# A change to a kernel

A Trainium2 kernel in raw Bass. Each change is traced through the code before it is run; then its result is given, and at the end why.

## The inputs

From the reference program:

~~~python
D_MODEL = 1024
BATCH = 1
SEQ = 1024
DEPTH = 2
N_MIXERS = 2
N_LRU_LAYERS = (DEPTH + N_MIXERS - 1) // N_MIXERS
N_RWKV_LAYERS = DEPTH // N_MIXERS
D_RNN = 1280
LRU_BLOCKS = 10
LRU_BLOCK = D_RNN // LRU_BLOCKS
CONV_WIDTH = 4
LRU_C = 8.0
LRU_MIN_RAD = 0.9
LRU_MAX_RAD = 0.999
RW_HEAD = 64
RW_HEADS = D_MODEL // RW_HEAD
LORA_DECAY = 64
LORA_AAA = 64
LORA_MV = 32
LORA_GATE = 160
N_SHIFT_MIX = 6
RW_GN_EPS = 64e-5
D_FF = ((8 * D_MODEL // 3 + 255) // 256) * 256
D_PLE = 256
RMS_EPS = 1e-6
_first_inputs = first_inputs
_narrow_inputs = first_inputs
DEPTH_2 = 1
CONV_WIDTH_2 = D_MODEL
CONV_SIZE = 31
SSM_WIDTH = D_MODEL // 2
SSM_GROUP = 16
SSM_GROUPS = SSM_WIDTH // SSM_GROUP
SSM_STATE = 64
DT_MIN = 0.001
DT_MAX = 0.1
LN_EPS = 1e-5
IN_SPLITS = (2 * CONV_WIDTH_2, CONV_WIDTH_2, SSM_WIDTH, SSM_WIDTH, D_MODEL, D_MODEL)
IN_WIDTH = sum(IN_SPLITS)
IN_OFFSETS = [int(v) for v in np.cumsum(IN_SPLITS)[:-1]]
_drawn_inputs = setup_inputs
def setup_inputs(seed=0):
    out = dict(first_inputs(seed))
    for name, value in second_inputs(seed + 1).items():
        if name != "x":
            out[name + "_2"] = value
    return out
def setup_inputs(seed=0):
    import zlib
    import numpy as np
    out = dict(_drawn_inputs(seed))
    spreads = {}
    factors = {'conv_b_2': 5.302,
     'conv_ln_gain_2': 3.648,
     'conv_ln_bias_2': 8.0,
     'ssm_lambda_re_2': 64.0,
     'ssm_lambda_im_2': 40.872,
     'ssm_log_dt_2': 44.208,
     'ssm_b_re_2': 57.296,
     'ssm_b_im_2': 58.672,
     'ssm_c_re_2': 58.928,
     'ssm_c_im_2': 56.64,
     'b_ssm_glu_2': 61.1,
     'post_norm_gain_2': 3.592}
    for name, (base, spread) in spreads.items():
        noise = np.random.default_rng([zlib.crc32(name.encode()), seed]).standard_normal(out[name].shape)
        drawn = base * np.exp(spread * noise) if base else spread * noise
        out[name] = jnp.asarray(drawn.astype(out[name].dtype))
    for name, factor in factors.items():
        out[name] = (out[name] * factor).astype(out[name].dtype)
    return out
~~~

## The kernel

This version passes the check below. Parts that the changes do not touch are left out, as marked.

~~~python
import numpy as np
import concourse.bass as bass
from concourse import mybir
from contextlib import ExitStack
P = 128
T = 1024
HALF = 512
D = 1024
DT = D // P
RNN = 1280
RT = RNN // P
FF = 2816
# ... lines 13 to 20 left out
CHUNK = 64
# ... lines 22 to 49 left out
    def passed(self, n):
        self.base += n
# ... lines 52 to 58 left out
def build(nc, A, out, stop=None, start=None):
# ... lines 60 to 63 left out
    with ctx:
# ... lines 65 to 125 left out
        def after(name, n):
            s = sig(name)
            return s.sem, s.at(n)
        def tick(name, by=1):
            return sig(name).sem, by
        def passed(counts):
            for name, n in counts.items():
                sig(name).passed(n)
# ... lines 134 to 144 left out
        class Flow:
# ... lines 146 to 192 left out
            def hi(self, act, upto):
                while self.next_hi <= min(upto, len(self.strips) - 1):
# ... lines 195 to 200 left out
                    act.activation(self.slot(whi, n), self.raw[n], ACT.Copy).then_inc(*tick("w_hi"))
# ... lines 202 to 212 left out
            def half(self, turn, h):
                return ps[self.bank_of[turn]][:, h, :]
# ... lines 215 to 218 left out
            def out(self, turn):
                return tick(f"ps_out_{self.bank_of[turn]}")
            def enter(self, pe, turn):
                if self.nth[turn] > 0:
                    pe.wait_ge(*self.free(turn))
# ... lines 224 to 249 left out
            def passed(self):
                n, j = len(self.strips), len(self.loads)
                passed({"w_in_0": 16 * ((j + 1) // 2), "w_in_1": 16 * (j // 2), "w_hi": n, "w_lo": n, "w_mm": n})
                passed({f"ps_out_{a}": n for a, n in enumerate(self.uses)})
# ... lines 254 to 311 left out
        class Fast:
# ... lines 313 to 330 left out
            def load(self, sp, q, k):
# ... lines 332 to 336 left out
                src = self.source[q][k // 2][:, :, (k % 2) * half * P:(k % 2 + 1) * half * P]
                sp.dma_start(self.block(2 + k, half), src.rearrange("m p n -> p m n")).then_inc(*tick(f"q_in_{k}", 16))
# ... lines 339 to 402 left out
            def passed(self):
                n = len(self.units)
                passed({f"q_in_{k}": 16 * n for k in range(4)})
                passed({"q_sum": 4 * n, "q_x": n, "q_p": n, "q_u": n, "q_c22": 2 * n, "q_7a": n})
        class FastOperand:
# ... lines 408 to 426 left out
            def high(self, act, i, j):
                act.wait_ge(*{0: after("n_raw", j + 1), 1: after("n_raw", 2 * j + 5), 4: after("n_raw", 2 * j + 6),
                              2: after("n_t", j + 1), 3: after("n_t", 2 * j + 6)}[i])
                act.activation(self.hx[i][:, j, :], self.lr[i][:, j, :], ACT.Copy).then_inc(*tick("n_hi"))
            def high_whole(self, act, i):
                act.wait_ge(*after("n_t", 16 if i == 6 else 20))
                act.activation(self.hx[i][:, :, :], self.lr[i][:, :, :], ACT.Copy).then_inc(*tick("n_hi"))
# ... lines 434 to 496 left out
            def passed(self):
                passed({"n_sq": DT, "n_sum": DT - 1, "n_raw": 12, "n_t": 20, "n_hi": 22, "n_lo": 12, "n_late": 4,
                        "n_norm": 1, "n_rms": 1})
        class LateOperand(FastOperand):
# ... lines 501 to 506 left out
            def high(self, act, i, j):
                act.wait_ge(*{0: after("n_raw", j + 1), 1: after("n_raw", j + 5), 2: after("n_t", j + 1)}[i])
                act.activation(self.hx[i][:, j, :], self.lr[i][:, j, :], ACT.Copy).then_inc(*tick("n_hi"))
            def high_whole(self, act, i):
                act.wait_ge(*(after("n_raw", 12) if i == 4 else after("n_t", {5: 8, 3: 12, 6: 16}[i])))
                act.activation(self.hx[i][:, :, :], self.lr[i][:, :, :], ACT.Copy).then_inc(*tick("n_hi"))
# ... lines 513 to 543 left out
            def passed(self):
                passed({"n_sq": DT, "n_sum": DT - 1, "n_raw": 12, "n_t": 16, "n_hi": 16, "n_lo": 12, "n_late": 4,
                        "n_norm": 1, "n_rms": 1})
        HX = dram("ffn_x", [len(FAST_GROUPS), 7, P, 4, HALF])
        class FastFeed:
# ... lines 549 to 584 left out
            def emit(self, block, tail, ahead=3):
# ... lines 586 to 651 left out
                def _(act):
# ... lines 653 to 664 left out
                    def high(v, i):
                        act.wait_ge(*after(f"x7_in_{i}", 16 * v))
                        act.activation(part(hx, v, i), part(lr, v, i), ACT.Copy).then_inc(*tick("x7_hi"))
# ... lines 668 to 724 left out
                    act.activation(ph, p, ACT.Copy).then_inc(*tick("p_hi"))
# ... lines 726 to 873 left out
            def passed(self):
                n, out = self.inner, self.count - self.inner
                passed({"p_in": 16, "p_hi": 1, "p_lo": 1, "gate_act": DT, "ple_done": DT, "q_g": 2 * n, "q_silu": 2 * n,
                        "q_v": n, "q_h": 2 * n, "q_t": 4 * n, "hx_g": 32 * n, "hx_e": 16 * n, "hx_s": 16 * n,
                        "q_c11": out, "q_efree": out, "q_sfree": out, "x7_hi": 21, "x7_lo": 21})
                passed({f"x7_in_{i}": 48 for i in range(7)})
# ... lines 880 to 906 left out
            def passed(self):
                passed({"tail_sq": DT, "tail_sum": DT - 1, "tail_mean": 1, "tail_r": 1})
        R_, G_ = (dram(f"rwd_{n}", [DT, P, T]) for n in "rg")
        PAIRS = T // (2 * CHUNK)
# ... lines 911 to 923 left out
        class SsmPrepare:
# ... lines 925 to 986 left out
            def states_out_of(self, act, c):
# ... lines 988 to 991 left out
                act.activation(self.two[:, :, :].rearrange("p z n -> p (z n)"), W.flat(turn), ACT.Copy).then_inc(*W.out(turn))
# ... lines 993 to 1158 left out
            def passed(self):
                passed({"sp_in": 48, "sp_dt": 1, "sp_angle": 1, "sp_mag": 1, "sp_sin": 2, "sp_chain": self.chain.n, "sp_rot": 1})
                passed({n: SU for n in ("sp_va", "sp_bt_mm", "sp_cq", "sp_gd_mm", "sp_gd")})
                passed({n: 16 * SU for n in ("sp_bt_out", "sp_cq_out", "sp_rot_out", "sp_gd_out")})
                passed({"h_kept": 16 * DT})
# ... lines 1164 to 1188 left out
        class TimeMixIn:
# ... lines 1190 to 1250 left out
            def emit(self, block, last_read):
# ... lines 1252 to 1274 left out
                def _(sp):
# ... lines 1276 to 1285 left out
                    def store(m):
# ... lines 1287 to 1289 left out
                        for i, (name, j) in enumerate((("ks", 0), ("aa", 2), ("rr", 1), ("ab", 3))):
                            sp.wait_ge(*after("op_q", 4 * m + i + 1))
                            if m >= DT - 2:
                                sp.dma_start(scan.ops[:, m, j, :], L[name](z)[:, 0:2 * CHUNK]).then_inc(*tick("scan_in_b", 16))
# ... lines 1294 to 1296 left out
                    def scan_first():
                        sp.wait_ge(*after("w_mm", at["k", DT - 1] + 1))
                        for t, name in ((scan.mask, "scan_mask"), (scan.level, "scan_level"), (scan.first, "scan_first")):
                            sp.dma_start(t[:, :, :], A[name]).then_inc(*tick("sc_const", 16))
                        sp.dma_start(scan.eye[:, :], A["scan_ident"]).then_inc(*tick("sc_const", 16))
# ... lines 1302 to 1308 left out
                        sp.dma_start(scan.ops[:, DT - 2:DT, 4, :], QD[0, :, DT - 2:DT, 4, :]).then_inc(*tick("scan_in_b", 16))
# ... lines 1310 to 1388 left out
                def _(act):
                    def x_high(z, k, src):
                        act.wait_ge(*x_free(z, k))
                        act.activation(xh[:, k, :], src, ACT.Copy).then_inc(*tick("tm_hi"))
# ... lines 1393 to 1409 left out
                    def moved(j):
# ... lines 1411 to 1414 left out
                        act.activation(qt[:, LEAD1:LEAD1 + T], W.flat(W.turn_of[n]), ACT.Copy).then_inc(*W.out(W.turn_of[n]))
                        W.hi(act, n + 3)
                    def hidden(j):
# ... lines 1418 to 1424 left out
                        act.activation(hid[j][0], p, ACT.Copy).then_inc(*tick("lora_hi"))
                    def put(key, turn, dst):
# ... lines 1427 to 1429 left out
                        act.wait_ge(*after("w_mm", at[key] + 1))
                        act.activation(stage[j % 3], W.flat(turn), ACT.Copy).then_inc(*W.out(turn))
                        act.wait_ge(*W.freed(turn))
                        act.dma_start(dst, in_pairs(stage[j % 3])).then_inc(*tick(f"tm_out_{j % 3}", 16))
                    def put_gate(j):
# ... lines 1435 to 1438 left out
                        act.activation(g_stage[:, j % 3, :], W.flat(turn), ACT.Copy).then_inc(*W.out(turn))
                        act.wait_ge(*W.freed(turn))
                        act.dma_start(in_pairs(G_[j, :, :]), in_pairs(g_stage[:, j % 3, :])).then_inc(*tick(f"tm_g_out_{j % 3}", 16))
                    def key_out(m):
# ... lines 1443 to 1450 left out
                        act.activation(L["ks"](z), W.flat(turn), ACT.Copy).then_inc(*W.out(turn))
# ... lines 1452 to 1468 left out
                    def powers(m):
# ... lines 1470 to 1473 left out
                        act.activation(pex[:, z, :, 1:1 + CHUNK], by_chunk(L["ss"](z)), ACT.Exp, scale=-DECAY).then_inc(*tick("op_p"))
                        act.wait_ge(*after("op_p", m + 1))
                        act.activation(L["ss"](z), L["ss"](z), ACT.Exp, scale=DECAY).then_inc(*tick("op_pi"))
                        act.activation(pc[:, m, :], pex[:, z, :, CHUNK], ACT.Copy).then_inc(*tick("op_pc"))
# ... lines 1478 to 1544 left out
                def _(dve):
                    def low(z, k, src):
                        dve.wait_ge(*after("tm_hi", DT * z + k + 1))
                        dve.tensor_tensor(xl[:, k, :], src, xh[:, k, :].bitcast(fp32), ALU.subtract).then_inc(*tick("tm_lo"))
# ... lines 1549 to 1604 left out
                    def finish(m):
# ... lines 1606 to 1618 left out
                        dve.tensor_tensor(by_chunk(rr), by_chunk(rr), pex[:, z, :, 1:1 + CHUNK], ALU.mult).then_inc(*tick("op_q"))
# ... lines 1620 to 1655 left out
                    dve.memset(reset[:, 0:T:CHUNK], 0.0).then_inc(*tick("op_consts"))
# ... lines 1657 to 1667 left out
            def passed(self):
                n = len(self.stored)
                passed({f"tm_out_{s}": 16 * ((n - s + 2) // 3) for s in range(3)})
                passed({"tm_x": DT, "tm_hi": 4 * DT, "tm_lo": 4 * DT, "mx_t": 3 * DT, "mx_x": 3 * DT, "x_free": 3 * (DT - 1),
                        "lora_act": 3, "lora_hi": 3, "lora_lo": 3, "w_scaled": 6, "tm_lead": 1, "op_consts": 3, "mu1": 2,
                        "op_q": 4 * DT, "g_mm": 6})
                passed({n: DT for n in ("sa_mm", "op_sq", "op_ab", "op_s", "op_p", "op_pi", "op_pc", "op_k2", "op_rk", "op_n2", "op_rksum",
                                        "op_log", "op_root", "op_kk", "op_b")})
                passed({f"op_{n}_in_{z}": 16 * DT // 2 for n in "rv" for z in range(2)})
                passed({f"tm_g_out_{s}": 16 * ((DT - s + 2) // 3) for s in range(3)})
                passed({f"op_out_{n}_{z}": 16 * DT // 2 for n in ("rr", "ks", "aa", "ab", "vv") for z in range(2)})
        @stage
        def first_layer():
            PART = (5, 5)
            with ExitStack() as c:
# ... lines 1683 to 1690 left out
                raw = at("hawk_y", [P, RT - 1, T], fp32, 72)
# ... lines 1692 to 1759 left out
                with nc.Block() as block:
# ... lines 1761 to 1824 left out
                    def _(act):
# ... lines 1826 to 1838 left out
                        def y_high(n):
# ... lines 1840 to 1842 left out
                            act.activation(ys[n][0], raw_y[n], ACT.Copy).then_inc(*tick("y_hi"))
# ... lines 1844 to 2059 left out
        def rwkv_scan(QD, pc, o, room):
            NC = T // CHUNK
            PAIRS = NC // 2
            LEVELS = 5
            RING = 4
            smask, slevel, sfirst, seye, ops, rt = room.mask, room.level, room.first, room.eye, room.ops, room.rt
            G, BK, UV, XX, Gx, NT, Wt = room.G, room.BK, room.UV, room.XX, room.Gx, room.NT, room.Wt
            AV, WA, S, grown, ys = room.AV, room.WA, room.S, room.grown, room.ys
            bank = [ps[b // 2][:, b % 2, :] for b in range(8)]
# ... lines 2069 to 2074 stand in the diff
                return t.unsqueeze(1).to_broadcast([P, DT, CHUNK])
            turn, incs = {}, []
            def claim(key, by=1):
                turn[key] = len(incs)
                incs.append(by)
            def claim_score(n):
                for h in range(2):
                    for e in range(2):
# ... lines 2083 to 2094 stand in the diff
                claim(("ys", n))
# ... lines 2096 to 2105 stand in the diff
                    for n in (n0, n0 + 1):
                        claim(("U", n), 2)
                        claim_state(n)
# ... lines 2109 to 2121 stand in the diff
                return sum(incs[t % RING:t:RING])
            def enter(pe, key):
                t = turn[key]
                if t >= RING:
                    pe.wait_ge(*after(f"ring_{t % RING}", used(t)))
            def out(key):
                return tick(f"ring_{turn[key] % RING}")
            def gone(key):
                t = turn[key]
                return after(f"ring_{t % RING}", used(t) + incs[t])
            def order(n, l):
                return 10 * (n // 2) + 2 * l + n % 2
            with nc.Block() as block:
                @block.sync
                def _(sp):
                    def load(p):
                        for h in range(2):
                            sp.wait_ge(*(after("pe_time", 4 * p) if h == 0 else after("pe_W", order(2 * p - 1, 0) + 1)))
                            sp.dma_start(ops[:, 4 * h:4 * h + 4, :, :].rearrange("p m j t -> p (m j t)"),
                                         QD[p, :, 4 * h:4 * h + 4, :, :].rearrange("p m j t -> p (m j t)"))\
                              .then_inc(*tick(f"ops_in_{h}", 16))
                    def load_rt(p):
                        if p >= 1:
                            sp.wait_ge(*after("pe_y", 2 * p))
# ... lines 2146 to 2148 left out
                    for p in range(PAIRS):
                        if p + 1 < PAIRS:
# ... lines 2151 to 2157 left out
                def _(pe):
                    def score(n):
                        x = ops[:, :, :, (n % 2) * CHUNK:(n % 2 + 1) * CHUNK]
                        for h in range(2):
# ... lines 2162 to 2165 left out
                            for e in range(2):
                                enter(pe, ("score", n, h, e))
                            for m in range(4 * h, 4 * h + 4):
                                for z, src in enumerate((BT, KT)):
                                    for e in range(2):
                                        r = half(e if z == 0 else 1 - e)
                                        mm = pe.matmul(four[place(("score", n, h, e))][r, m - 4 * h, :].rearrange("p (j t) -> p j t", j=2),
                                                       x[half(e), m, src, :], x[half(e), m, AT:RTS + 1, :],
                                                       start=True, stop=True)
                            mm.then_inc(*tick("pe_score"))
                    def raw(n):
                        x = ops[:, :, :, (n % 2) * CHUNK:(n % 2 + 1) * CHUNK]
                        for e in range(2):
                            enter(pe, ("raw", n, e))
                        for m in range(DT):
                            for z, (w, y) in enumerate(((BT, AT), (AT, BT))):
                                for e in range(2):
                                    r = half(e if z == 0 else 1 - e)
# ... lines 2184 to 2208 stand in the diff
                        else:
                            pe.wait_ge(*after("sc_XX", 2 * order(n, l - 1) + 2))
                        pe.wait_ge(*after("sc_NT", order(n, l) + 1))
                    def w_tile(n, l, m):
                        a = n % 2
                        for e in range(2):
                            mm = pe.matmul(eight[2 * a][half(e), m, :], NT[half(1 - e), a, (5 * (n // 2) + l) % 3, m, :],
# ... lines 2216 to 2222 left out
                    def w_beside_u(n, l, k):
# ... lines 2224 to 2230 left out
                        u.then_inc(*tick("pe_U"))
                    def x_step(n, l):
                        a = n % 2
                        pe.wait_ge(*after("sc_W", order(n, l) + 1))
                        for m in range(DT):
                            for e in range(2):
                                x, w = XX[half(e), n % 4, e, m, :], Wt[half(e), a, m, :]
                                mm = pe.matmul(eight[2 * a + e][half(e), m, :], w, x, start=True, stop=True)
                                if l < LEVELS - 1:
                                    mm = pe.matmul(eight[2 * a + e][half(1 - e), m, :], x, w, start=True, stop=True)
                        mm.then_inc(*tick("pe_XX"))
# ... lines 2242 to 2248 stand in the diff
                        for m in range(DT):
                            for e in range(2):
                                pe.matmul(eight[place(("WA", n))][half(e), m, :], UV[half(e), n % 4, e, m, :],
                                          XX[half(e), n % 4, e, m, :], start=True, stop=True)
                            for e in range(2):
                                mm = pe.matmul(eight[place(("AV", n))][half(e), m, :], G[half(1 - e), n % 4, e, m, 0:CHUNK],
                                               UV[half(1 - e), n % 4, e, m, :], start=True, stop=True)
                        mm.then_inc(*tick("pe_last"))
                    def u_ready(n):
                        pe.wait_ge(*gone(("AV", n)))
                        pe.wait_ge(*after("sc_S", n + 1))
                        enter(pe, ("U", n))
                    def u_tile(n, m):
                        a = n % 2
                        for e in range(2):
                            pe.matmul(eight[place(("U", n))][half(e), m, :], XX[half(e), n % 4, e, m, :], AV[half(e), a, m, :],
                                      start=True, stop=False)
                        for e in range(2):
                            mm = pe.matmul(eight[place(("U", n))][half(e), m, :], WA[half(e), a, m, :], S[half(e), a, m, :],
                                           start=False, stop=True)
                        return mm
                    def u_step(n):
                        u_ready(n)
                        for m in range(DT):
                            mm = u_tile(n, m)
                        mm.then_inc(*tick("pe_U"))
# ... lines 2275 to 2280 stand in the diff
                                mm = pe.matmul(eight[place(("S", n))][half(e), m, :], BK[:, n % 4, e, m, :], UV[:, n % 4, e, m, :],
                                               start=True, stop=True)
                        mm.then_inc(*tick("pe_S"))
                        enter(pe, ("yu", n))
                        for m in range(DT):
                            for e in range(2):
                                mm = pe.matmul(eight[place(("yu", n))][half(e), m, :], UV[:, n % 4, e, m, :],
                                               G[:, n % 4, e, m, CHUNK:2 * CHUNK], start=True, stop=True)
                        enter(pe, ("ys", n))
                        pe.wait_ge(*after("rt_in", 16 * (n // 2 + 1)))
                        for m in range(DT):
                            for e in range(2):
                                mm = pe.matmul(eight[place(("ys", n))][half(e), m, :], S[half(e), a, m, :], rt[half(e), m, a * CHUNK:(a + 1) * CHUNK],
                                               start=True, stop=True)
                        mm.then_inc(*tick("pe_y"))
# ... lines 2296 to 2302 stand in the diff
                        def w_both(l):
                            if inner:
                                for n in pair:
                                    w_step(n, l)
                        def x_both(l):
                            if inner:
                                for n in pair:
                                    x_step(n, l)
                        for z in range(2):
                            if inner and before:
                                w_step(pair[0], z)
                                w_beside_u(pair[1], z, n0 + z)
# ... lines 2315 to 2321 left out
                        w_both(2)
                        if ahead:
                            score(n1)
                        x_both(2)
                        if ahead:
# ... lines 2327 to 2333 stand in the diff
                        w_both(4)
                        if ahead:
# ... lines 2336 to 2363 stand in the diff
                        if n >= 2:
                            act.wait_ge(*after("pe_U", n - 1))
                        act.activation(WA[:, a, :, :], eight[place(("WA", n))], ACT.Copy).then_inc(*out(("WA", n)))
                        act.activation(AV[:, a, :, :], eight[place(("AV", n))], ACT.Copy).then_inc(*out(("AV", n)))
                    def u_out(n):
                        act.wait_ge(*after("pe_U", n + 1))
                        act.activation(UV[half(1), n % 4, 1, :, :], eight[place(("U", n))][half(1), :, :], ACT.Copy)\
                           .then_inc(*out(("U", n)))
                    def y_out(n):
                        act.wait_ge(*after("pe_y", n + 1))
                        if n >= 1:
                            act.wait_ge(*gone(("yu", n - 1)))
# ... lines 2376 to 2382 stand in the diff
                        pair, n0, n1 = (2 * p, 2 * p + 1), 2 * p - 2, 2 * p + 2
                        inner, before, ahead = p < PAIRS, p > 0, p < PAIRS - 1
                        def w_both(l):
                            if inner:
                                for n in pair:
# ... lines 2388 to 2390 left out
                            if before:
                                u_out(n0 + z)
                                y_out(n0 + z)
                        w_both(2)
                        if ahead:
# ... lines 2396 to 2409 stand in the diff
                        for e in range(2):
                            pl.wait_ge(*gone(("raw", n, e)))
                            pl.tensor_tensor(XX[:, n % 4, e, :, :], XX[:, n % 4, e, :, :], by_m(seye[:, :]), ALU.add)\
                              .then_inc(*tick("sc_eye_added"))
                    def level(n, l):
                        k = 5 * (n // 2) + l
                        if k >= 3:
                            pl.wait_ge(*after("pe_W", order(n, l - 3) + 1 if l >= 3 else order(n - 2, l + 2) + 1))
# ... lines 2418 to 2424 stand in the diff
                        if p == 0:
                            for n in pair:
                                eye(n)
                                ready(n)
                                level(n, 0)
                            for l in (1, 2):
                                for n in pair:
                                    level(n, l)
                        for l in (3, 4):
                            for n in pair:
                                level(n, l)
                        if p < PAIRS - 1:
                            for n in (n1, n1 + 1):
# ... lines 2438 to 2440 left out
                            for l in (1, 2):
                                for n in (n1, n1 + 1):
                                    level(n, l)
                @block.vector
                def _(dve):
                    def score_out(n):
                        for h in range(2):
                            dve.wait_ge(*after("pe_score", 2 * n + h + 1))
                            if n >= 4 and h == 0:
                                dve.wait_ge(*after("pe_y", n - 3))
# ... lines 2451 to 2454 left out
                    def raw_out(n):
                        dve.wait_ge(*after("pe_raw", n + 1))
                        if n >= 4:
                            dve.wait_ge(*after("pe_U", n - 3))
                        for e in range(2):
                            dve.tensor_tensor(XX[:, n % 4, e, :, :], eight[place(("raw", n, e))], by_m(sfirst[:, e, :]), ALU.mult)\
                               .then_inc(*out(("raw", n, e)))
# ... lines 2462 to 2472 left out
                    def u_out(n):
                        dve.wait_ge(*after("pe_U", n + 1))
                        dve.tensor_copy(UV[half(0), n % 4, 0, :, :], eight[place(("U", n))][half(0), :, :]).then_inc(*out(("U", n)))
                    def state_out(n):
                        a = n % 2
                        dve.wait_ge(*after("pe_S", n + 1))
                        dve.wait_ge(*after("sc_S", n + 1))
                        dve.tensor_tensor(grown[:, :, :], eight[place(("S", n))], S[:, a, :, :], ALU.add).then_inc(*out(("S", n)))
                        dve.wait_ge(*gone(("S", n)))
                        if n >= 1:
                            dve.wait_ge(*after("pe_y", n))
                        dve.tensor_tensor(S[:, 1 - a, :, :], grown[:, :, :], pc[:, :, n:n + 1].to_broadcast([P, DT, HEAD]), ALU.mult)\
                           .then_inc(*tick("sc_S"))
                    def y_out(n):
                        dve.wait_ge(*after("pe_y", n + 1))
                        dve.wait_ge(*gone(("ys", n)))
# ... lines 2489 to 2491 left out
                    dve.wait_ge(*after("sc_const", 64))
# ... lines 2493 to 2495 left out
                    for p in range(PAIRS + 1):
                        pair, n0, n1 = (2 * p, 2 * p + 1), 2 * p - 2, 2 * p + 2
                        inner, before, ahead = p < PAIRS, p > 0, p < PAIRS - 1
# ... lines 2499 to 2509 left out
                        if ahead:
                            score_out(n1)
                        x_both(2)
                        if ahead:
                            raw_out(n1)
                        x_both(3)
                        if ahead:
                            score_out(n1 + 1)
                            raw_out(n1 + 1)
                        x_both(4)
            passed({"sc_const": 64, "scan_in_a": 16, "scan_in_b": 160, "h_back": 16 * DT})
            passed({"ops_in_0": 16 * (PAIRS - 1), "ops_in_1": 16 * (PAIRS - 1), "rt_in": 16 * PAIRS,
# ... lines 2522 to 2528 stand in the diff
                self.W, self.o, self.hi, self.lo, self.bn, self.g, self.rs, self.sq = W, o, hi, lo, bn, g, rs, sq
                self.xs = [(hi[:, k, :], lo[:, k, :]) for k in range(DT)]
                self.vars = [W.extra(k % 2) for k in range(4)]
                self.sums = [W.extra(2 + k % 2) for k in range(DT)]
                self.vars += [W.extra(2 + k % 2) for k in range(4, DT)]
                self.at = [W.strip(A["rw_o"][m, :, :], DT) for m in range(2)]
                self.at += [W.strip(A["rw_o"][m, :, :], DT) for m in range(2, DT)]
            def emit(self, block, Y, fast):
# ... lines 2537 to 2539 left out
                def _(sp):
                    def load(k):
                        for name, dst, src in (("bn", self.bn, BN), ("g", self.g, G_)):
                            if k >= 3:
                                sp.wait_ge(*after("ro_gated", k - 2))
                            sp.dma_start(dst[:, k % 3, :], src[k, :, :]).then_inc(*tick(f"ro_{name}_in_{k % 3}", 16))
# ... lines 2546 to 2588 left out
                def _(act):
# ... lines 2590 to 2604 left out
                    def high(k):
                        act.wait_ge(*after("ro_gated", k + 1))
                        act.activation(self.hi[:, k, :], o[:, k, :], ACT.Copy).then_inc(*tick("ro_hi"))
# ... lines 2608 to 2686 left out
            def passed(self):
                passed({n: DT for n in ("ro_sum", "ro_sq", "ro_var", "ro_root", "ro_n", "ro_b", "ro_gated", "ro_hi", "ro_lo")})
                passed({f"ro_{n}_in_{k}": 16 * ((DT - k + 2) // 3) for n in ("bn", "g") for k in range(3)})
        class Tail:
# ... lines 2691 to 2705 left out
            def scalar(self, act, m):
# ... lines 2707 to 2711 left out
                for z in range(2):
                    dst = self.sums[z] if m == 0 else self.squares[z]
                    if z == 0:
                        act.activation(dst, H[:, m, :], ACT.Square, scale=self.weight[:, m:m + 1]).then_inc(*tick("tail_sq"))
                    else:
                        act.activation(dst, H[:, m, :], ACT.Square).then_inc(*tick("tail_sq"))
# ... lines 2718 to 2738 left out
            def passed(self):
                passed({"tail_sq": 2 * DT, "tail_sum": 2 * DT - 2, "tail_mean": 2, "tail_r": 2, "tail_g2": 2, "tail_weight": 1})
        ZC, GC, GS, XD = (dram(f"hyd_{n}", [DT, P, T]) for n in ("zc", "gc", "gs", "x"))
        U_, ZS = (dram(f"hyd_{n}", [SU, P, T]) for n in ("u", "zs"))
        class HybridIn:
# ... lines 2744 to 2760 left out
            def emit(self, block, last_read):
# ... lines 2762 to 2767 left out
                dst = {"zc": ZC, "u": U_, "zs": ZS, "gc": GC, "gs": GS}
# ... lines 2769 to 2788 left out
                def _(act):
                    tail.scalar_root(act, 0)
                    act.wait_ge(*after("w_mm", last_read + 1))
                    for m in range(DT):
                        act.wait_ge(*after("x12", m + 1))
                        act.activation(xh[:, m, :], tmp[m % 2], ACT.Copy).then_inc(*tick("x12_hi"))
                    tail.scalar_root(act, 1)
                    for key, n in zip(order, at):
# ... lines 2797 to 2803 left out
                        elif kind != "ca":
# ... lines 2805 to 2809 left out
                            act.dma_start(dst[kind][i, :, :], stage[:, j % 4, :]).then_inc(*tick(f"hy_out_{j % 4}", 16))
# ... lines 2811 to 2891 left out
            def passed(self):
                passed({"x12": DT, "x12_hi": DT, "x12_lo": DT, "x_done": DT, "gain": 1, "cu_lead": 1,
                        "taps": (TAPS + 1) * DT})
                passed({f"x_out_{m}": 16 for m in range(DT)})
                passed({f"hy_out_{s}": 4 * len(self.stored) for s in range(4)})
# ... lines 2897 to 2950 left out
        def hybrid():
            with ExitStack() as c:
# ... lines 2953 to 2976 left out
                with nc.Block() as block:
# ... lines 2978 to 3047 left out
                    def _(act):
# ... lines 3049 to 3054 left out
                        def y_high(m):
                            act.wait_ge(*after("glu_z", m + 1))
                            act.wait_ge(*after("w_mm", at_glu[-1] + 1))
                            act.activation(yh[:, m, :], y[:, m, :], ACT.Copy).then_inc(*tick("y_hi"))
                        def silu(k):
                            act.activation(H[:, k, :], H[:, k, :], ACT.Silu, bias=pcol("ln_b2", k)).then_inc(*tick("ln_act"))
                        def c_high(k):
                            act.wait_ge(*after("ln_y", k + 1))
                            act.activation(ch[:, k, :], H[:, k, :], ACT.Copy).then_inc(*tick("c_hi"))
                        W.hi(act, 1)
                        for m in range(SU):
                            act.activation(yh[:, m, :], y[:, m, :], ACT.Copy).then_inc(*tick("y_hi"))
# ... lines 3067 to 3084 left out
                        for m in range(DT):
                            W.hi(act, at_so[m] + 2)
                            act.wait_ge(*after("co_added", m + 1))
                            act.activation(mh[:, m, :], H[:, m, :], ACT.Copy).then_inc(*tick("m_hi"))
# ... lines 3089 to 3174 left out
        def ssm(U_, y, rs):
            HS = SC * SSM_H
            with ExitStack() as c:
# ... lines 3178 to 3192 left out
                with nc.Block() as block:
# ... lines 3194 to 3295 left out
                    def _(act):
                        def turned(k):
                            act.wait_ge(*after("pe_ut", k + 1))
                            act.activation(ut[:, 8 * k:8 * k + 8, :].rearrange("p g c -> p (g c)"), flat[1], ACT.Copy).then_inc(*tick("su_t"))
                        def states(k):
# ... lines 3301 to 3303 left out
                            act.activation(b[:, k % 2, :, :, :].rearrange("p z q c -> p (z q c)"), flat[2], ACT.Copy).then_inc(*tick("sb_b"))
# ... lines 3305 to 3499 left out
~~~

## The check

Each version is built for the chip and then run in the instruction-level simulator with its race detector on. The run must end, and the outputs must be finite and agree with the reference within bounds. A version can fail by a data race, a semaphore race, a deadlock, NaN or inf, wrong values, a read of memory that it has not written, or a refusal by the build. The simulator fills memory that was never written with NaN and refuses most reads of bytes that still belong to an earlier tile. The race detector takes semaphore waits and drains, with what follows from them, as order. Queue order serves between TensorE's matmuls and transposes, except in the row-tile case below; on another engine it does not order a compute instruction's write after an earlier compute instruction's read, whatever the distance. It also counts as data races, when nothing orders them, two engines on one PSUM bank and 32-partition quadrant, reads included; two matmuls from different row tiles of one tiling mode into one bank and quadrant; and two Pool instructions in which different Q7 cores both read or both write the same 16 partitions, the cores being counted from each operand's start partition. A wait on an engine's compute instruction covers its earlier compute instructions. Most reads of SBUF or PSUM bytes last written under another tensor's name are refused, padding included.

## Change 1, to the kernel above

~~~diff
--- before.py
+++ after.py
@@ -2069,6 +2069,7 @@
             eight = [b.rearrange("p (m t) -> p m t", m=DT) for b in bank]
             four = [b.rearrange("p (m t) -> p m t", m=4) for b in bank]
             AT, RTS, BT, KT, VT = range(5)
+            TURNED = ((AT, VT), (BT, KT))
             def half(e):
                 return slice(e * HEAD, (e + 1) * HEAD)
             def by_m(t):
@@ -2083,12 +2084,10 @@
                         claim(("score", n, h, e))
             def claim_raw(n):
                 for e in range(2):
-                    claim(("raw", n, e))
-                claim(("bx", n))
-            def claim_time(n):
-                for z in range(2):
-                    for e in range(2):
-                        claim(("time", n, z, e))
+                    claim(("raw", n, e), 2)
+            def claim_time(p, z, y):
+                for e in range(2):
+                    claim(("time", p, z, y, e), 2)
             def claim_state(n):
                 claim(("S", n))
                 claim(("yu", n))
@@ -2096,10 +2095,14 @@
             def claim_last(n):
                 claim(("WA", n))
                 claim(("AV", n))
-            for n in range(2):
-                claim_score(n)
-                claim_raw(n)
-                claim_time(n)
+            claim_score(0)
+            claim_raw(0)
+            claim_time(0, 0, 0)
+            claim_time(0, 0, 1)
+            claim_score(1)
+            claim_raw(1)
+            claim_time(0, 1, 0)
+            claim_time(0, 1, 1)
             for p in range(PAIRS + 1):
                 n0, n1 = 2 * p - 2, 2 * p + 2
                 if p > 0:
@@ -2109,13 +2112,16 @@
                 if p < PAIRS - 1:
                     claim_score(n1)
                     claim_raw(n1)
-                    claim_time(n1)
+                    claim_time(p + 1, 0, 0)
+                    claim_time(p + 1, 0, 1)
                     claim_score(n1 + 1)
                     claim_raw(n1 + 1)
-                    claim_time(n1 + 1)
+                    claim_time(p + 1, 1, 0)
                 if p < PAIRS:
                     claim_last(2 * p)
                     claim_last(2 * p + 1)
+                if p < PAIRS - 1:
+                    claim_time(p + 1, 1, 1)
             def place(key):
                 return 4 + turn[key] % RING
             def used(t):
@@ -2184,25 +2190,15 @@
                                     mm = pe.matmul(eight[place(("raw", n, e))][r, m, :], x[half(e), m, w, :], x[half(e), m, y, :],
                                                    start=True, stop=True)
                         mm.then_inc(*tick("pe_raw"))
-                        enter(pe, ("bx", n))
+                    def in_time(p, z, y):
+                        pe.wait_ge(*after("sc_const", 64))
+                        for e in range(2):
+                            enter(pe, ("time", p, z, y, e))
                         for m in range(DT):
                             for e in range(2):
-                                mm = pe.matmul(eight[place(("bx", n))][half(1 - e), m, :], x[half(e), m, BT, :],
-                                               x[half(e), m, AT, :], start=True, stop=True)
-                        mm.then_inc(*tick("pe_bx"))
-                    def in_time(n):
-                        x = ops[:, :, :, (n % 2) * CHUNK:(n % 2 + 1) * CHUNK]
-                        pe.wait_ge(*after("sc_const", 64))
-                        for z, pair in enumerate(((BT, KT), (AT, VT))):
-                            for e in range(2):
-                                enter(pe, ("time", n, z, e))
-                            for m in range(DT):
-                                for y, src in enumerate(pair):
-                                    for e in range(2):
-                                        r = half(e if y == 0 else 1 - e)
-                                        mm = pe.matmul(eight[place(("time", n, z, e))][r, m, :], x[half(e), m, src, :],
-                                                       seye[half(e), :], start=True, stop=True)
-                            mm.then_inc(*tick("pe_time"))
+                                mm = pe.transpose(eight[place(("time", p, z, y, e))][:, m, :],
+                                                  ops[half(e), m, TURNED[z][y], :], seye[half(e), :])
+                        mm.then_inc(*tick("pe_time"))
                     def w_ready(n, l):
                         if l == 0:
                             pe.wait_ge(*after("sc_eye_added", 2 * n + 2))
@@ -2242,7 +2238,7 @@
                     def last(n):
                         a = n % 2
                         pe.wait_ge(*after("sc_XX", 2 * order(n, LEVELS - 1) + 2))
-                        pe.wait_ge(*gone(("time", n, 1, 1)))
+                        pe.wait_ge(*gone(("time", n // 2, 0, 1, 1)))
                         pe.wait_ge(*gone(("score", n, 1, 1)))
                         enter(pe, ("WA", n))
                         enter(pe, ("AV", n))
@@ -2275,6 +2271,7 @@
                     def state(n):
                         a = n % 2
                         pe.wait_ge(*gone(("U", n)))
+                        pe.wait_ge(*gone(("time", n // 2, 1, 1, 1)))
                         enter(pe, ("S", n))
                         for m in range(DT):
                             for e in range(2):
@@ -2296,7 +2293,8 @@
                     for n in range(2):
                         score(n)
                         raw(n)
-                        in_time(n)
+                        in_time(0, n, 0)
+                        in_time(0, n, 1)
                     for p in range(PAIRS + 1):
                         pair, n0, n1 = (2 * p, 2 * p + 1), 2 * p - 2, 2 * p + 2
                         inner, before, ahead = p < PAIRS, p > 0, p < PAIRS - 1
@@ -2327,7 +2325,8 @@
                             raw(n1)
                         w_both(3)
                         if ahead:
-                            in_time(n1)
+                            in_time(p + 1, 0, 0)
+                            in_time(p + 1, 0, 1)
                         x_both(3)
                         if ahead:
                             score(n1 + 1)
@@ -2336,28 +2335,34 @@
                             raw(n1 + 1)
                         x_both(4)
                         if ahead:
-                            in_time(n1 + 1)
+                            in_time(p + 1, 1, 0)
                         if inner:
                             for n in pair:
                                 last(n)
+                        if ahead:
+                            in_time(p + 1, 1, 1)
                 @block.scalar
                 def _(act):
                     def w_out(n, l):
                         act.wait_ge(*after("pe_W", order(n, l) + 1))
                         act.activation(Wt[:, n % 2, :, :], eight[2 * (n % 2)], ACT.Copy).then_inc(*tick("sc_W"))
                     def bx_out(n):
-                        act.wait_ge(*after("pe_bx", n + 1))
+                        act.wait_ge(*after("pe_raw", n + 1))
                         if n >= 2:
                             act.wait_ge(*after("sc_NT", order(n - 2, LEVELS - 1) + 1))
-                        act.activation(Gx[:, n % 2, :, :], eight[place(("bx", n))], ACT.Copy).then_inc(*out(("bx", n)))
-                    def time_out(n):
-                        for z, dst in enumerate((BK, UV)):
-                            act.wait_ge(*after("pe_time", 2 * n + z + 1))
-                            if n >= 4:
-                                act.wait_ge(*after("pe_y", n - 3))
-                            for e in range(2):
-                                act.activation(dst[:, n % 4, e, :, :], eight[place(("time", n, z, e))], ACT.Copy)\
-                                   .then_inc(*out(("time", n, z, e)))
+                        for e in range(2):
+                            act.activation(Gx[half(1 - e), n % 2, :, :], eight[place(("raw", n, e))][half(e), :, :], ACT.Copy)\
+                               .then_inc(*out(("raw", n, e)))
+                    def time_out(p, z, y):
+                        dst = (UV, BK)[z]
+                        act.wait_ge(*after("pe_time", 4 * p + 2 * z + y + 1))
+                        if p >= 2:
+                            act.wait_ge(*after("pe_y", 2 * p - 2))
+                        for e in range(2):
+                            for a in range(2):
+                                act.activation(dst[half(e if y == 0 else 1 - e), (2 * p + a) % 4, e, :, :],
+                                               eight[place(("time", p, z, y, e))][half(a), :, :], ACT.Copy)\
+                                   .then_inc(*out(("time", p, z, y, e)))
                     def last_out(n):
                         a = n % 2
                         act.wait_ge(*after("pe_last", n + 1))
@@ -2376,7 +2381,8 @@
                         act.activation(ys[:, :, :], eight[place(("ys", n))], ACT.Copy).then_inc(*out(("ys", n)))
                     for n in range(2):
                         bx_out(n)
-                        time_out(n)
+                        time_out(0, n, 0)
+                        time_out(0, n, 1)
                     for name in ("op_out_ks_0", "op_out_ks_1", "op_out_ab_0", "op_out_ab_1"):
                         act.wait_ge(*after(name, 0))
                     for p in range(PAIRS + 1):
@@ -2396,14 +2402,17 @@
                             bx_out(n1)
                         w_both(3)
                         if ahead:
-                            time_out(n1)
+                            time_out(p + 1, 0, 0)
+                            time_out(p + 1, 0, 1)
                         w_both(4)
                         if ahead:
                             bx_out(n1 + 1)
-                            time_out(n1 + 1)
+                            time_out(p + 1, 1, 0)
                         if inner:
                             for n in pair:
                                 last_out(n)
+                        if ahead:
+                            time_out(p + 1, 1, 1)
                 @block.gpsimd
                 def _(pl):
                     def eye(n):
@@ -2418,7 +2427,8 @@
                         pl.tensor_tensor(NT[:, n % 2, k % 3, :, :], Gx[:, n % 2, :, :], by_m(slevel[:, l, :]), ALU.mult)\
                           .then_inc(*tick("sc_NT"))
                     def ready(n):
-                        pl.wait_ge(*gone(("bx", n)))
+                        for e in range(2):
+                            pl.wait_ge(*gone(("raw", n, e)))
                     pl.wait_ge(*after("sc_const", 64))
                     for p in range(PAIRS):
                         pair, n1 = (2 * p, 2 * p + 1), 2 * p + 2
@@ -2522,7 +2532,7 @@
                     "pe_score": 2 * NC, "pe_time": 2 * NC, "sc_eye_added": 2 * NC})
             passed({f"ring_{b}": sum(incs[b::RING]) for b in range(RING)})
             passed({n: LEVELS * NC for n in ("pe_W", "pe_XX", "sc_W", "sc_NT")})
-            passed({n: NC for n in ("pe_raw", "pe_bx", "pe_last", "pe_U", "pe_S", "pe_y")})
+            passed({n: NC for n in ("pe_raw", "pe_last", "pe_U", "pe_S", "pe_y")})
             passed({"sc_XX": 2 * LEVELS * NC, "sc_S": NC + 1})
         class TimeMixOut:
             def __init__(self, W, o, hi, lo, bn, g, rs, sq):
~~~

### Trace

1. The diff, hunk by hunk.
- `TURNED = ((AT, VT), (BT, KT))`: a constant for the source index into `ops`.
- `claim_raw` now claims each `("raw", n, e)` with 2 increments and drops the `bx` turn. `claim_time(p, z, y)` claims two turns with 2 increments each.
- Prologue and loop claims are reordered. This moves ring turns, banks 4 to 7 and the `ring_0..3` counts.
- PE: the `bx` matmuls and `pe_bx` are removed. `in_time` becomes `pe.transpose` of `ops[half(e), m, src, :]` into `eight[...][:, m, :]`, with one `pe_time` tick a call.
- `last` waits `gone(("time", n // 2, 0, 1, 1))`. `state` adds a wait on `gone(("time", n // 2, 1, 1, 1))`.
- PE call sites: four `in_time` calls a pair, the last one after `last`.
- ACT `bx_out` waits `pe_raw`, reads the raw banks, writes `Gx` halves and ticks the raw ring. `time_out` makes four copies a call into `UV` or `BK`.
- ACT call sites follow the PE order.
- Pool `ready` waits on the raw turns.
- `passed` drops `pe_bx`.

2. Transpose shapes. The input is 64 partitions by 2·CHUNK = 128 elements, so the output is 128 partitions by 64, which matches `eight[...][:, m, :]` (512/8 = 64 columns). The identity `seye[half(e), :]` starts on the same partition as the input. Do the row tiles e = 0 and e = 1 share a bank? They take consecutive turns, so their banks differ. The dtype of `ops` stands in lines left out.

3. Prologue turns, bank = 4 + t % 4:
- score(0): t0–3.
- raw(0): t4, t5, banks 4 and 5.
- time(0,0,0): t6, t7; time(0,0,1): t8, t9.
- score(1): t10–13.
- raw(1): t14, t15, banks 6 and 7.
- time(0,1,0): t16, t17; time(0,1,1): t18, t19.

PE runs `score(n); raw(n); in_time(0, n, 0); in_time(0, n, 1)` for n = 0, 1, the same order as the claims. In the loop the claims run U and state, score, raw, time(·,0,0), time(·,0,1), score, raw, time(·,1,0), last twice, time(·,1,1). The printed PE calls agree with that order.

4. Increments against claims. Each raw turn gets one tick from DVE `raw_out` and one from ACT `bx_out`, total 2. Each time turn gets ticks for a = 0 and a = 1, total 2. On `ring_0`, t0 adds 1, t4 adds 2 and t8 adds 2. `enter` for t8 waits for `used(8)` = 3, which needs both readers of t4. Can a mix of increments meet 3 early? Ticks for t8 come only after PE passes that `enter`, so the value 3 has one meaning. `pe_time` totals 4 · 8 = 32 = 2·NC, equal to the constant in `passed`.

5. The two readers of a raw bank. `bx_out` has these lines:
- `act.wait_ge(*after("pe_raw", n + 1))`
- for n ≥ 2, a wait on `sc_NT`
- a read of `eight[place(("raw", n, e))][half(e), :, :]`

`raw_out` has these:
- `dve.wait_ge(*after("pe_raw", n + 1))`
- for n ≥ 4, a wait on `pe_U`
- a read of `eight[place(("raw", n, e))]` on all 128 partitions

For n = 0, e = 0, ACT reads bank 4, partitions 0–63 (quadrants 0 and 1), and DVE reads bank 4, quadrants 0–3. For e = 1, ACT reads bank 5, quadrants 2 and 3, and DVE reads all of bank 5. Before the change ACT read its own `bx` bank.

6. Is either read ordered before the other at n = 0? In the printed lines `bx_out(0)` is ACT's first work in this block, and its only wait is `pe_raw` ≥ 1. That tick follows from PE's `enter` for t4 and t5, which waits for DVE's `score_out(0)` ticks on `ring_0` and `ring_1`. Those DVE instructions come before `raw_out(0)`, and `raw_out(0)` itself needs `pe_raw` ≥ 1, so it cannot precede that tick. ACT's read is therefore not ordered after DVE's.

In the other direction `raw_out(0)` waits for `pe_raw` only. The printed DVE waits before it are `sc_const` and `pe_score`. The DVE prologue (lines 2493 to 2495) is left out, and the diff adds no wait to the vector block. A wait there on ACT's raw tick could not exist, because that tick is new.

The Trainium skill, "PSUM — Partial Sum Buffer", states that a ScalarE read and a VectorE read on one bank and quadrant collide, even on disjoint columns. The check counts this case as a data race. The two reads are released by one increment and are unordered on every schedule.

7. Does the existing shared turn `("U", n)` excuse this? There ACT reads `[half(1), :, :]` and DVE reads `[half(0), :, :]`, so the quadrants are disjoint. The raw turn differs, since DVE's footprint covers ACT's.

8. Middle trip, n = 4 (n1 at p = 1). ACT also waits for `sc_NT` ≥ order(2, 4) + 1 = 19, which is Pool's `level(2, 4)` and depends on chunk 2's data. DVE also waits for `pe_U` ≥ 1. Neither wait follows from the other engine's read of raw(4), so the conflict repeats. At n = 15 the structure is the same.

9. Values of `Gx`. The old matmul put BTₑᵀ·ATₑ on `half(1 - e)`. In `raw`, z = 0 computes (BT, AT) onto `r = half(e)` of bank ("raw", n, e). ACT copies `half(e)` to `Gx[half(1 - e)]`, the same product on the same partitions. The input and output start partitions differ (0 to 64); the Trainium skill does not say whether ACT accepts that shift.

10. Values of `BK` and `UV`. Before, y = 0 landed on `half(e)` and y = 1 on `half(1 - e)`, with (BT, KT) going to `BK` and (AT, VT) to `UV`. Now `dst = (UV, BK)[z]` matches `TURNED`. Output partitions `half(a)` hold the times of chunk 2p + a, and they go to slot (2p + a) % 4. The mapping holds.

11. Overwrite guards. At p = 2 `time_out` writes slots 0 and 1, last used by chunks 0 and 1. It waits for `pe_y` ≥ 2, the end of `state(1)`, which covers PE's reads of both. Of `UV` and `BK`, `last` reads only `UV`, complete at time(p,0,1,1), and a wait on that ACT instruction covers the earlier copies. `state` reads `BK`, and the new wait covers it. Pool's overwrite guard for `Gx` (`sc_NT`) is kept, and `ready` needs both raw ticks.

12. The reload of `ops`. `load(p)` for h = 0 waits for `pe_time` ≥ 4p. For p = 1 that is in_time(0,1,1), the last reader of pair 0. For p = 2 it is in_time(1,1,1), now at the end of trip 0, and `score(4)` comes in trip 1, so no cycle forms. For h = 1, p = 2 the wait is `pe_W` ≥ order(3, 0) + 1 = 12, a tick in trip 1 that follows all of trip 0's transposes. Both halves stay protected.

13. Ring cycle at the end of a trip. time(p+1,1,1) takes the banks of WA and AV of chunk 2p, four turns back. ACT frees them in `last_out(2p)`, which comes before `time_out(p + 1, 1, 1)` and needs only `pe_last` and an earlier `pe_U`. PE issues both earlier, so the enter is satisfiable.

14. Weighing. Counts, ring order, values and reload guards close on printed lines. The builder's handling of the transpose and of the partition-shifted copies is not decidable from the printed code. The fault of steps 5 and 6 is certain on every schedule and is met at chunk 0, bank 4, quadrants 0 and 1, where `bx_out(0)` and `raw_out(0)` read with no order between them. The forecast is a data race by PSUM bank conflict.

Verdict before the run: it fails with a data race (chance of passing: 4 in 100).

### Result

The version failed with a data race.

~~~text
PsumBankConflict: PSUM bank conflict (core 0): Activation READ(psC) and the earlier DVE READ(psC) both use PSUM bank 4, partitions 0-31, and nothing orders them: the earlier instruction is DVE instruction #980 and engine Activation is only synchronized with DVE instructions through #977.
Prior Instruction I-21219 : DVE TensorTensor wait:S[signal42]>=42 out=[dt.float32@sc_XX_327_set:[[4096, 128], [1, 512]]] in=[dt.float32@psC_set:[[1024, 128], [1, 512]], dt.float32@sc_first_324_set:[[128, 128], [0, 8], [1, 64]]] op=AluOpType.mult  update:S[signal53]++1
Current Instruction I-20405 : ACT Activation wait:S[signal42]>=42 out=[dt.float32@sc_Gx_334_set+65536:[[1024, 64], [1, 512]]] in=[dt.float32@psC_set:[[1024, 64], [1, 512]], 0, 1, 0] func=ActivationFunctionType.Copy  update:S[signal53]++1
~~~

## Trying a fix

Steps 5 and 6 found it: the Activation `Copy` of `bx_out(0)` and DVE #980, the `mult` of `raw_out(0)`, read bank 4, partitions 0-31, after the same `signal42` ≥ 42; DVE order reaches only #977. `bx_out` must wait for DVE's tick, the turn's first.

~~~diff
--- before.py
+++ after.py
@@ -2352,4 +2352,6 @@
                             act.wait_ge(*after("sc_NT", order(n - 2, LEVELS - 1) + 1))
                         for e in range(2):
+                            t = turn[("raw", n, e)]
+                            act.wait_ge(*after(f"ring_{t % RING}", used(t) + 1))
                             act.activation(Gx[half(1 - e), n % 2, :, :], eight[place(("raw", n, e))][half(e), :, :], ACT.Copy)\
                                .then_inc(*out(("raw", n, e)))
~~~

ACT cannot tick before its wait, so `used(t) + 1` can only be DVE's read. ACT's own tick follows that wait, and the next turn enters after both. `raw_out` follows `x_both(2)` or `x_both(3)`, whose `w_out` copies ACT issues earlier, so no cycle appears in the printed lines. The left-out DVE prologue, the transposes' values and the shifted copies remain as risks; the order of reads is closed for every chunk. Chance of passing: 76 in 100.

The patched version passed the check.

The run confirms that the wait on DVE's tick, `used(t) + 1`, orders both readers of each raw bank, and that no deadlock follows through the left-out DVE prologue; the patched version was not run on a chip. The patch cures the fault. ACT's copy can no longer overlap or precede DVE's read of the same raw turn, so it also comes after what that read waits for, such as `pe_U` for n ≥ 4. The transposes and the claims stay as changed. The printed code shows no other place to mend.

## Why change 1 failed

The rule comes from the Trainium skill, "PSUM — Partial Sum Buffer": ScalarE and VectorE may not be on one bank and 32-partition quadrant at once, two reads included. Before the change, the separate `bx` turn kept ACT off the bank while DVE read it, so `raw_out` was the only reader of a raw turn.

A run on a chip could go wrong too (not run): the same page reports status 1004 and mostly wrong data for readers that overlap in time.

The trace in hindsight. The forecast was right, and steps 5 and 6 decided it. Step 6 rested partly on the left-out DVE prologue; the message confirms that no wait there orders the reads. Step 2 left the dtype of `ops` to left-out lines. The patched version leaves the transposes and the partition-shifted copies into `Gx`, `BK` and `UV` otherwise untouched, and it passed, so the doubts of steps 2, 9 and 14 are settled for the build and the simulator; on a chip they are not run.

To carry over. When a change gives a PSUM bank an access from another engine, a read included, compare the 32-partition quadrants of both accesses. Where they overlap, one access must be ordered after the completion of the other, by semaphore waits or drains, with what follows from them; a wait on the tick of that access or of a later compute instruction of its engine serves. A shared wait on the producing matmul does not order two readers, since it releases both together.
